# A change to a kernel

A Trainium2 kernel in raw Bass. Each change is traced through the code before it is run; then its result is given, and at the end why.

## The inputs

From the reference program:

~~~python
D_MODEL = 1024
BATCH = 1
SEQ = 512
DEPTH = 1
DEC_BATCH = 8
DEC_SEQ = 1
PAST_LEN = 2048
PAGE_SIZE = 128
HEAD_DIM = 64
N_HEADS = D_MODEL // HEAD_DIM
N_KV = 4
HPG = N_HEADS // N_KV
CMP_STRIDE = 16
CMP_BLOCK = 2 * CMP_STRIDE
CMP_HIDDEN = HEAD_DIM
SEL_BLOCK = 64
N_SELECT = 16
WINDOW = 512
Q_BLOCK = 128
S5_WIDTH = D_MODEL // 2
S5_CH = 16
S5_GROUPS = S5_WIDTH // S5_CH
S5_STATE = 64
D_FF = 4 * D_MODEL
D_Q = N_HEADS * HEAD_DIM
D_KV = N_KV * HEAD_DIM
D_IN = D_Q + 6 * D_KV + 3 * N_HEADS + S5_WIDTH + 2 * D_MODEL
SPLITS = [D_Q, D_Q + 6 * D_KV, D_Q + 6 * D_KV + 3 * N_HEADS, D_Q + 6 * D_KV + 3 * N_HEADS + S5_WIDTH]
EPS = 1e-6
NEG = -1e30
FORCE = 1e4
WIN_CACHE = min(WINDOW, PAST_LEN)
N_PAGES = PAST_LEN // PAGE_SIZE
N_PHYS = DEC_BATCH * N_PAGES + max(1, (DEC_BATCH * N_PAGES) // 4)
kernel_name = 'nsa_s5_gated_hybrid_step'
~~~

The reference program's inputs, by name, type and shape:

~~~text
x_prompt: float32 [1, 512, 1024]
x_sample: float32 [8, 1, 1024]
cache_kv_cmp: float32 [160, 128, 2, 4, 64]
cache_kv_slc: float32 [160, 128, 2, 4, 64]
state_kv_win: float32 [8, 512, 2, 4, 64]
state_s5: float32 [8, 32, 64, 2]
page_table: int32 [8, 16]
norm_mix_pre: float32 [1024]
norm_mix_post: float32 [1024]
norm_mlp_pre: float32 [1024]
norm_mlp_post: float32 [1024]
w_in: float32 [1024, 5168]
cmp_pe_k: float32 [32, 64]
cmp_w1_k: float32 [32, 64, 64]
cmp_w2_k: float32 [64, 64]
cmp_pe_v: float32 [32, 64]
cmp_w1_v: float32 [32, 64, 64]
cmp_w2_v: float32 [64, 64]
s5_a_re: float32 [32, 64]
s5_a_im: float32 [32, 64]
s5_log_dt: float32 [32]
s5_b_re: float32 [32, 64, 16]
s5_b_im: float32 [32, 64, 16]
s5_c_re: float32 [32, 16, 64]
s5_c_im: float32 [32, 16, 64]
s5_d: float32 [512]
s5_w_glu: float32 [512, 512]
s5_b_glu: float32 [512]
w_branch_nsa: float32 [1024, 1024]
w_branch_s5: float32 [512, 1024]
w_out: float32 [1024, 1024]
w_mlp_up: float32 [1024, 4096]
w_mlp_down: float32 [4096, 1024]
~~~

## The kernel

This version passes the check below. Parts that the changes do not touch are left out, as marked.

~~~python
from contextlib import ExitStack
import numpy as np
import concourse.bass as bass
from concourse import mybir
ALU = mybir.AluOpType
ACT = mybir.ActivationFunctionType
AX = mybir.AxisListType.X
F32 = mybir.dt.float32
BF16 = mybir.dt.bfloat16
I32 = mybir.dt.int32
P = 128
D = 1024
KD = D // P
T = 512
TT = T // P
NB = 8
NT = T + NB
# ... lines 18 to 21 left out
NG, HPG, DH = 4, 4, 64
# ... lines 23 to 36 left out
NCOL = NK + NB
# ... lines 38 to 51 left out
NS = 3
CO_ID = 0
# ... lines 54 to 98 left out
W_OUT, W_UP = 16, 20
SU += [(kind, c, x) for kind, c in MLP_SEQ for x in range(4)]
W_END = len(SU) - 4
# ... lines 102 to 163 left out
def build(nc, a):
    with ExitStack() as ctx:
        def sb(name, shape, dt=F32):
            return ctx.enter_context(nc.sbuf_tensor(name, shape, dt))
        def sem(name):
            return ctx.enter_context(nc.semaphore(name))
# ... lines 170 to 174 left out
        QO = sb("QO", [P, 2 * KD * NT])
        KVU = sb("KVU", [P, 12 * NT])
        kvs = sb("kvs", [NB, 3 * KVW])
        R = sb("R", [P, 17920])
# ... lines 179 to 185 left out
        ident = consts[:, CO_ID:CO_ID + P]
# ... lines 187 to 191 left out
        gT = tiny(2 * KD).rearrange("p (w k) -> p w k", w=2)
# ... lines 193 to 200 left out
        ssq, rstd = tiny(5), tiny(5)
        epsb = tiny(1)
# ... lines 203 to 214 left out
        pmx = tiny(4)
        PS = ctx.enter_context(nc.psum_tensor("PS", [P, 8, 512], F32))
# ... lines 217 to 240 left out
        yg_ready = sem("yg_ready")
        ssq_ready = sem("ssq_ready")
# ... lines 243 to 257 left out
        ends_full = sem("ends_full")
        ends_free = sem("ends_free")
# ... lines 260 to 266 stand in the diff
        keys_pool = [sem(f"keys_pool{i}") for i in range(7)]
        kt_ready = sem("kt_ready")
        qm_zero = sem("qm_zero")
        qm_ready = sem("qm_ready")
# ... lines 271 to 277 stand in the diff
        w1_in = sem("w1_in")
        xt_full = sem("xt_full")
# ... lines 280 to 320 left out
        tu_ready = sem("tu_ready")
        tm_ready = sem("tm_ready")
# ... lines 323 to 328 stand in the diff
        ws_ready = sem("ws_ready")
        pr_full = sem("pr_full")
        pr_copied = sem("pr_copied")
        pr_added = sem("pr_added")
        mid_ready = sem("mid_ready")
        sum_ready = sem("sum_ready")
        yt_full = sem("yt_full")
        yt_sq = sem("yt_sq")
# ... lines 337 to 360 left out
        UC = QO[:, KD * NT:KD * NT + NST * UCW].rearrange("p (i k) -> p i k", i=NST)
        KPS = QO[:, 6464:6976].rearrange("p (i c) -> p i c", i=NST)
        DI = QO[:, 6976:7488].rearrange("p (i c) -> p i c", i=NST)
        I4 = QO[:, 7488:7520]
        STS = QO[:, 4160:4416].rearrange("p (c r) -> p c r", r=2)
        STP = QO[0:NST, 4416:4672].rearrange("p (c r) -> p c r", r=2)
        nat = QO[0:NST, 3120:3504].rearrange("p (k c) -> p k c", k=3)
        ldt2 = QO[0:NST, 3504:3506]
        gnat = QO[0:2 * KD, 3520:3648]
# ... lines 370 to 376 stand in the diff
        EXT = (PS[:, 6, :], KVU[:, 1040:1552])
        BAS = KVU[:, 4 * NT:4 * NT + 2048].rearrange("p (r i t) -> p r i t", r=2, i=NST)
        st0 = KVU[:, 0:256]
        zst = QO[:, 6224:6224 + 2 * NT].rearrange("p (s t) -> p s t", s=2)
        kst = QO[:, 7264:8288].rearrange("p (s t c) -> p s t c", s=2, t=TT)
# ... lines 382 to 387 left out
        XT = QO[:, 6224:8272].rearrange("p (s c) -> p s c", s=4)
# ... lines 389 to 398 left out
        SA = QO[:, 4160:6209]
        SAT = SA[:, 0:2048].rearrange("p (x a t) -> p a x t", a=4, t=32)
        SW = R[:, 13921:14434]
# ... lines 402 to 413 left out
        PTA = R[:, 1536:4096].rearrange("p (g c) -> p g c", c=P)
# ... lines 415 to 423 left out
        PTPC = [R[:, c:c + 512].rearrange("p (g c) -> p g c", g=NG) for c in (14784, 15296, 15808, 1024)]
        PCF = [R[:, c:c + 512].rearrange("p (h n) -> p h n", n=32) for c in (15968, 16796, 17308, 3072)]
        PCP = [x[:, :, 0:NCP] for x in PCF]
        sgl = R[:, 0:4 * NT].rearrange("p (k t) -> p k t", t=NT)
        RES = [KVU[:, 2 * NT * j:2 * NT * j + 2 * NT].rearrange("p (s t) -> p s t", s=2) for j in range(4)]
        mT = R[:, 14 * NT:22 * NT].rearrange("p (k t) -> p k t", t=NT)
        zo = R[:, 0:8 * NT].rearrange("p (k t) -> p k t", t=NT)
        TO = R[:, 4160:7280].rearrange("p (i k t) -> p i k t", i=3, k=4)
# ... lines 432 to 438 stand in the diff
        TF = R[:, 8320:11440].rearrange("p (i k t) -> p i k t", i=3, k=4)
        TH = R[:, 11440:14560].rearrange("p (i k t) -> p i k t", i=3, k=4)
        WSB = [R[:, 14560:16608], QO[:, 0:2048], QO[:, 5 * D:7 * D]]
        CXB = [[R[:, c:c + HALF] for c in (16608, 16868, 17128, 17388)],
               [QO[:, c:c + HALF] for c in (2048, 2308, 2568, 2828)],
               [R[:, c:c + HALF] for c in (4160, 4420, 4680, 4940)],
               [KVU[:, c:c + HALF] for c in (4160, 4420, 4680, 5760)]]
        def weight_sums(w):
            ws = WSB[0 if w % 2 == 0 else 1 if w < W_OUT else 2].rearrange("p (i k c) -> p i k c", i=4, k=4)
            return [ws[:, j, 0:2] if SU[w][0] == "s5" else ws[:, j] for j in range(4)]
        def unit_work(w):
            return CXB[0 if w % 2 == 0 else 1 if w < W_OUT else 2 if w < W_UP else 3]
        yacc = KVU[:, 0:KD * NT].rearrange("p (k t) -> p k t", t=NT)
        ytp = R[:, 0:TT * D].rearrange("p (t d) -> p t d", d=D)
        yts = R[0:NB, 8320:8320 + D]
        def unit_blocks(w):
            kind, c, x = SU[w]
            lo, hi = slice(0, HALF), slice(HALF, NT)
            if w < W_OUT:
                dst = RES[("ga", "gb", "na", "s5").index(kind)]
                return dst[:, 0, lo], dst[:, 0, hi], dst[:, 1, lo], dst[:, 1, hi]
            dst = zo if kind == "out" else F[:, c % 2] if kind == "up" else yacc
            return dst[:, 2 * x, lo], dst[:, 2 * x, hi], dst[:, 2 * x + 1, lo], dst[:, 2 * x + 1, hi]
        YT_AFTER = {W_OUT + 1: (0, (0, 1)), W_OUT + 2: (0, (2, 3)), W_OUT + 3: (0, (6, 7)),
                    W_END + 1: (1, (0, 1)), W_END + 2: (1, (2, 3)), W_END + 3: (1, (6, 7))}
        YT_INSIDE = {W_OUT + 3: (0, (4, 5)), W_END + 3: (1, (4, 5))}
        NONE = (0, ())
        YT_BASE = (W_OUT, W_END)
        def yt_tiles(table, w):
            g, tiles = table.get(w, NONE)
            return [(g, m) for m in tiles]
# ... lines 470 to 528 left out
        CW = [(0, NB, 0, kind) for kind in range(2)]
# ... lines 530 to 551 left out
        def scale_probs(eng, n, i, x, j, c0):
# ... lines 553 to 555 left out
            S = PP[:, n % 2, j, c0:c0 + P * (t + 1)]
# ... lines 557 to 566 left out
        def _(sp):
            sp.dma_start(consts[:, 0:P], a["consts"][:, 0:P]).then_inc(consts_in, 16)
            for t in range(TT):
                sp.dma_start(xtm[:, t, :], a["x_prompt"][0, P * t:P * t + P, :]).then_inc(x_in[t], 16)
            sp.dma_start(xtm[0:NB, TT, :], a["x_sample"].rearrange("b o d -> (b o) d")).then_inc(x_in[TT], 16)
# ... lines 572 to 607 left out
            for n, (kind, arg, count, _) in enumerate(PLAN):
# ... lines 609 to 612 left out
                S = slab(n)
                done = slab_in[n % NS]
                if kind == "win":
                    c0, w = arg
                    sp.dma_start(S[:, 0:KD * w].rearrange("p (k c) -> p k c", c=w),
                                 wq[:, :, c0:c0 + w]).then_inc(done, 16)
# ... lines 619 to 630 left out
                elif kind == "q":
                    dst = S.rearrange("p (k h j d) -> p k h j d", k=KD, h=HPG, j=2)
                    for j in range(2):
                        for h in range(HPG):
                            c0 = ((2 * arg[0] + j) * HPG + h) * DH
                            sp.dma_start(dst[:, :, h, j, :], wq[:, :, c0:c0 + DH]).then_inc(done, 16)
                    if n == 1:
                        state_load()
                elif kind == "cmp":
                    for s_ in kv_store:
                        sp.wait_ge(s_, 16)
                    for q in range(4):
                        sp.dma_start(S[32 * q:32 * q + 32, 0:2048], a["kv_cmp_prompt"].rearrange(
                            "o (n q s) k g d -> q (o n) (s k g d)", q=4, s=4)[q]).then_inc(done, 16)
                    key_loads(14, 15)
                elif kind == "winrows":
                    kv, bh = arg
                    dst = S.rearrange("p (b g c) -> p b g c", b=4, g=4)
                    for b4 in range(4):
                        src = a["state_kv_win"][4 * bh + b4 if kv else 2 * b4 + bh].rearrange("(g t) k x d -> t k g (x d)", t=P)[:, kv]
                        sp.dma_start(dst[:, b4], src).then_inc(done, 16)
                elif kind == "vpage":
                    dst = S.rearrange("p (x c) -> p x c", x=16)
                    for x in range(16):
                        at = slab_page(arg, x)
                        v = sp.value_load(pages[0:1, at:at + 1], min_val=0, max_val=N_PHYS - 1)
                        sp.dma_start(dst[:, x, :], slc[bass.DynSlice(v, 1)].rearrange("o t c -> (o t) c")
                                     [:, 256:512]).then_inc(done, 16)
                elif kind == "glu":
                    sp.dma_start(S[:, 0:2048].rearrange("p (k c) -> p k c", k=4),
                                 a["s5_w_glu"].rearrange("(k p) c -> p k c", p=P)).then_inc(done, 16)
                elif kind == "gate":
                    dst = S.rearrange("p (w k c) -> p w k c", w=2, c=2 * P)
                    for w in range(2):
                        c0 = C_GM + w * D + 2 * P * arg[0]
                        sp.dma_start(dst[:, w], wq[:, :, c0:c0 + 2 * P]).then_inc(done, 16)
                elif kind == "branch":
                    c0 = 2 * P * arg[0]
                    dst = S[:, 0:2048].rearrange("p (k c) -> p k c", c=2 * P)
                    wn = a["w_branch_nsa"].rearrange("(q j h d) c -> q j d h c", q=2, j=2, h=HPG)
                    for q in range(2):
                        for j in range(2):
                            sp.dma_start(dst[64 * j:64 * j + 64, 4 * q:4 * q + 4, :],
                                         wn[q, j][:, :, c0:c0 + 2 * P]).then_inc(done, 16)
                    sp.dma_start(S[:, 2048:3072].rearrange("p (k c) -> p k c", c=2 * P),
                                 a["w_branch_s5"].rearrange("(k p) c -> p k c", p=P)[:, :, c0:c0 + 2 * P]
                                 ).then_inc(done, 16)
                elif kind == "out":
                    sp.dma_start(S.rearrange("p (k c) -> p k c", c=512),
                                 a["w_out"].rearrange("(k p) c -> p k c", p=P)[:, :, 512 * arg[0]:512 * arg[0] + 512]
                                 ).then_inc(done, 16)
                elif kind == "up":
                    sp.dma_start(S.rearrange("p (k c) -> p k c", c=512),
                                 a["w_mlp_up"].rearrange("(k p) c -> p k c", p=P)
                                 [:, :, D * arg[0] + 512 * arg[1]:D * arg[0] + 512 * arg[1] + 512]).then_inc(done, 16)
                elif kind == "down":
                    sp.dma_start(S.rearrange("p (k c) -> p k c", c=512),
                                 a["w_mlp_down"].rearrange("(k p) c -> p k c", p=P)
                                 [:, KD * arg[0]:KD * arg[0] + KD, 512 * arg[1]:512 * arg[1] + 512]).then_inc(done, 16)
        ROWS = [P] * TT + [NB]
# ... lines 691 to 693 left out
        def _(pool):
            n_ch = [0]
            def link(ins):
                n_ch[0] += 1
                ins.then_inc(pool_ch, 1)
                pool.wait_ge(pool_ch, n_ch[0])
# ... lines 700 to 756 left out
            for n, (kind, arg, _, count) in enumerate(PLAN):
# ... lines 758 to 760 left out
                b, half = arg
                for c in range(2):
                    pool.indirect_dma_start(
                        slab(n)[:, 2048 * c:2048 * c + 2048], None, cmp_rows, bass.IndirectOffsetOnAxis(
                            ap=row_cmp[:, 4 * b + 2 * half + c:4 * b + 2 * half + c + 1], axis=0)).then_inc(rows_in[n % NS], 16)
# ... lines 766 to 776 left out
                ins.then_inc(as_p, 1)
            pool.dma_start(a["kv_win_sample"][:, 0:WIN - 1].rearrange("b t k g d -> b (t k g d)"),
# ... lines 779 to 787 stand in the diff
                    G(C12, u2, p5, ALU.add).then_inc(mid_ready, 1)
                    pool.wait_ge(pr_added, 5 * w + 3)
                    G(C22, u3, p5, ALU.add).then_inc(sum_ready, 1)
                    continue
                pool.wait_ge(pr_added, 5 * w - 5)
                G(C11, C11, q1, ALU.add)
                G(C22, C22, p5, ALU.add)
                pool.wait_ge(pr_added, 5 * w + 1)
                link(G(C12, C12, p5, ALU.add))
                G(C12, C12, u2, ALU.add).then_inc(mid_ready, 1)
# ... lines 798 to 803 stand in the diff
            n_ch = [0]
            def link(ins):
                n_ch[0] += 1
                ins.then_inc(act_ch, 1)
                act.wait_ge(act_ch, n_ch[0])
            def root(c0, c1, rows):
                return nc.scalar.activation(ssq[0:rows, c0:c1], ssq[0:rows, c0:c1], ACT.Sqrt, scale=1.0 / D,
                                            bias=epsb[0:rows, :])
            def rms(src, junk_, ready):
                for t, r in enumerate(ROWS):
                    ready(t)
                    link(nc.scalar.activation(junk_[0:r, :], src[0:r, t, :], ACT.Square,
                                              accum_out=ssq[0:r, t:t + 1]))
                    root(t, t + 1, r).then_inc(root_ready, 1)
            for k, name in enumerate(("s5_a_re", "s5_a_im")):
                act.dma_start(nat[:, k, :], a[name].rearrange("(i g) n -> i (g n)", g=2)).then_inc(par_in, 16)
            act.dma_start(ldt2, a["s5_log_dt"].rearrange("(i g) -> i g", g=2)).then_inc(par_in, 16)
            for w, name in enumerate(("norm_mix_pre", "norm_mlp_pre")):
                act.dma_start(gnat[KD * w:KD * w + KD, :], a[name].rearrange("(k p) -> k p", p=P)).then_inc(gains_in, 16)
            act.wait_ge(par_in, 16 * N_PAR)
            nc.scalar.activation(nat[:, 2, :].rearrange("p (g n) -> p g n", g=2),
                                 ldt2.unsqueeze(2).to_broadcast([NST, 2, N5]), ACT.Copy).then_inc(nat_ready, 1)
# ... lines 826 to 828 left out
            rms(xtm, junk, lambda t: act.wait_ge(x_in[t], 16))
# ... lines 830 to 832 left out
            nc.scalar.activation(sh, ang2, ACT.Sin, scale=0.5).then_inc(trig_ready, 1)
            for r, name in enumerate(("s5_c_re", "s5_c_im")):
# ... lines 835 to 837 left out
            def chunk_copies(ii):
# ... lines 839 to 845 left out
                nc.scalar.activation(UC[96:128, ii::4, NB + NK:UCW], uT[rows, :, T:NT],
                                     ACT.Copy).then_inc(chunks_ready, 1)
# ... lines 848 to 857 left out
            for u, unit in enumerate(UNITS):
# ... lines 859 to 861 left out
                if kind == "gemm" and unit[4][0] != "gn":
                    to = unit[4]
                    scale = 1.0
                    if to[0] == "u":
                        dst = uT[:, to[1], :]
                    elif to[0] == "q":
                        dst = qT[:, to[1], :]
                        scale = DH ** -0.5
                    elif to[1] > 0 and to[2] < 2:
                        act.wait_ge(kt_ready, 2)
                        dst = kT[:, 2 * (to[1] - 1) + to[2], :]
                    else:
                        dst = zst[:, to[2] % 2, :]
# ... lines 875 to 879 left out
                elif kind == "tr":
# ... lines 881 to 883 left out
                    if c > 0 and m >= 2:
                        dst = vtm[:, :, 256 * (c - 1) + P * (m - 2):256 * (c - 1) + P * (m - 1)]
                    else:
                        dst = kst[:, nkv % 2]
                    nc.scalar.activation(kvs[:, KVW * c + P * m:KVW * c + P * m + P], pr[0:NB, 1, 0:P], ACT.Copy)
                    nc.scalar.activation(dst, pr[:, 0, :].rearrange("p (t c) -> p t c", t=TT),
                                         ACT.Copy).then_inc(pair_free, 1)
# ... lines 891 to 893 left out
                    act.dma_start(out, dst).then_inc(kv_store[nkv % 4], 16)
# ... lines 895 to 904 left out
                elif kind == "ct":
# ... lines 906 to 908 left out
                    src = pr[:, 0, :].rearrange("p (i g c) -> p g i c", g=2, c=C5)
                    for g in range(2):
                        rows = slice(64 * g, 64 * g + 64)
                        nc.scalar.activation(C0P[rows, r, :, 16 * g:16 * g + 16], src[rows, g], ACT.Copy,
                                             scale=-1.0 if r else 1.0)
# ... lines 914 to 916 left out
                elif kind == "y":
                    ii = unit[1]
                    rows = slice(32 * ii, 32 * ii + 32)
                    src = pr[:, :, 0:2 * NCOL].rearrange("p h (m k) -> p h m k", m=2)
# ... lines 921 to 956 left out
            def xt_evac(r, w):
# ... lines 958 to 961 left out
                nc.scalar.activation(XT[:, r % 4, 0:w], PS[:, bank, 0:w], ACT.Copy).then_inc(xt_ready, 1)
# ... lines 963 to 985 left out
            for v in range(10):
# ... lines 987 to 995 left out
                if v < 9:
                    dst = PTPC[v] if v < 4 else PTA[:, 4 * v - 16:4 * v - 12, :]
# ... lines 998 to 1003 left out
            for n in range(NTK + 3):
                if 2 <= n <= NTK + 1:
# ... lines 1006 to 1010 left out
                    nc.scalar.activation(blocks(m, PTP[:, m % 2, 0, :], P * (t + 1)),
                                         blocks(m, PS[:, 5, :], P * (t + 1)), ACT.Copy).then_inc(at_a, 1)
# ... lines 1013 to 1020 left out
                if n >= 3 and TASKS[n - 3][3] == 1:
                    act.wait_ge(ao_full, n - 2)
                    nx = TASKS[n - 3][4]
                    nc.scalar.activation(out_block(n - 3), PS[:, 7, 0:P * nx].rearrange("p (x c) -> p x c", x=nx),
                                         ACT.Copy).then_inc(ao_free, 1)
# ... lines 1026 to 1031 left out
            def gates(w):
                if 0 <= w < W_OUT and SU[w][0] in ("ga", "gb"):
                    act.wait_ge(pr_added, 5 * w + 5)
# ... lines 1035 to 1044 stand in the diff
                        nc.scalar.activation(sqj[:, t, :], bank_of("t", g, m)[:, P * t:P * t + P], ACT.Square,
                                             accum_out=sqm[:, t, m:m + 1])
                    nc.scalar.activation(sqj[0:NB, TT, :], bank_of("s", g, m)[0:NB, 0:P], ACT.Square,
                                         accum_out=sqm[0:NB, TT, m:m + 1]).then_inc(yt_sq, 1)
            for w in range(len(SU)):
                q1, p5 = unit_work(w)[0:2]
                if w >= 2:
                    act.wait_ge(pr_added, 5 * (w - 1))
                    act.wait_ge(sum_ready, w - 1)
                for i, to in ((1, q1), (2, p5)):
                    act.wait_ge(pr_full, 7 * w + i)
                    nc.scalar.activation(to, product_of(w, i), ACT.Copy).then_inc(pr_copied, 1)
                gates(w - 1)
                if w == W_OUT:
                    act.wait_ge(pr_added, 5 * W_OUT)
                    act.wait_ge(sum_ready, W_OUT)
                    act.dma_start(x1[:, 0:TT, :], a["x_prompt"].rearrange("o (t p) d -> p (o t) d", p=P)
                                  ).then_inc(x2_in, 16)
# ... lines 1063 to 1081 stand in the diff
                    act.dma_start(a["y_sample"].rearrange("b o d -> (b o) d"), x1[0:NB, TT, :]).then_inc(stores, 16)
            act.wait_ge(stores, 16 * 8)
        @block.vector
        def _(dve):
            n_ch = [0]
            def link(ins):
                n_ch[0] += 1
                ins.then_inc(dve_ch, 1)
# ... lines 1090 to 1096 stand in the diff
                        w = ROWS[t]
                        dve.wait_ge(xnt_full, v + 1)
                        V.tensor_tensor(hT[:, 4 * half:4 * half + 4, P * t:P * t + w],
                                        PS[:, 4 + v % 4, 0:4 * w].rearrange("p (k c) -> p k c", k=4),
                                        gains[:, 4 * half:4 * half + 4].unsqueeze(2).to_broadcast([P, 4, w]),
                                        ALU.mult).then_inc(xnt_free, 1)
# ... lines 1103 to 1115 stand in the diff
                evac(4)
            dve.wait_ge(par_full, 1)
            V.tensor_copy(par3, PS[:, 0, 0:3 * NST]).then_inc(par_ready, 1)
            dve.wait_ge(gains_full, 1)
            V.tensor_copy(gflat, PS[:, 1, 0:2 * KD]).then_inc(gains_ready, 1)
# ... lines 1121 to 1124 left out
            link(V.tensor_scalar(s5t, ang, 1.0 / TWO_PI, None, ALU.mult))
            link(V.tensor_scalar(s5t, s5t, RND, RND, ALU.add, ALU.subtract))
# ... lines 1127 to 1133 stand in the diff
            link(V.tensor_tensor(abr, mag, cs, ALU.mult))
            link(V.tensor_tensor(abi, mag, sn, ALU.mult))
# ... lines 1136 to 1139 left out
            link(V.reciprocal(den, den))
# ... lines 1141 to 1309 left out
            def permute(w):
                if w >= len(CW):
                    return
                k, b, half, kind = CW[w]
# ... lines 1314 to 1433 left out
            V.reduce_max(dmx[:, 1:2], pmx, AX, negate=True).then_inc(samax, 1)
# ... lines 1435 to 1454 left out
            for n in range(NTK + 2):
                if n < NTK:
# ... lines 1457 to 1459 left out
                    S = PS[:, bank:bank + 2, :]
                    if nx == 2:
                        S = S.rearrange("p j (x c) -> p (j x) c", x=2)
# ... lines 1463 to 1466 left out
                if 1 <= n <= NTK:
# ... lines 1468 to 1470 left out
                    V.reciprocal(ainv[:, k:k + 2 * nx], asm[:, k:k + 2 * nx]).then_inc(as_rec, 1)
# ... lines 1472 to 1492 left out
            def weight_sum(w, i):
                n, A11, A12, A21, A22 = unit_weights(w)
                S1, S2, S3, S4 = weight_sums(w)
                if i == 0:
# ... lines 1497 to 1499 left out
                    link(V.tensor_tensor(S1, A21, A22, ALU.add))
# ... lines 1501 to 1513 left out
            def row_scales(which):
                dve.wait_ge(yt_sq, KD * which + KD)
                V.tensor_reduce(ssq[:, 0:TT], sqm[:, 0:TT, :], AX, ALU.add)
# ... lines 1517 to 1523 stand in the diff
                                       ALU.mult, ALU.add).then_inc(x1_ready, 1)
            dve.wait_ge(ao_free, NTK // 2)
# ... lines 1526 to 1538 left out
            ins.then_inc(ot_done, 1)
            dve.wait_ge(ot_done, 1)
            token_sums(oT, TO).then_inc(to_ready, 1)
# ... lines 1542 to 1548 stand in the diff
                V.tensor_tensor(sample, bank_of("s", g, m)[0:NB, 0:P], gain[0:NB, c], ALU.mult)
                V.tensor_tensor(prompt, bank_of("t", g, m).rearrange("p (t c) -> p t c", t=TT),
                                gain[:, c].unsqueeze(1).to_broadcast([P, TT, P]), ALU.mult).then_inc(yg_ready, 1)
# ... lines 1552 to 1560 left out
            for w, (kind, c, x) in enumerate(SU):
# ... lines 1562 to 1564 left out
                def add_product(i, to, other):
                    dve.wait_ge(pr_full, 7 * w + i)
                    V.tensor_tensor(to, product_of(w, i), other, ALU.add).then_inc(pr_added, 1)
# ... lines 1568 to 1576 left out
                dve.wait_ge(pr_added, 5 * w + 1)
# ... lines 1578 to 1581 left out
                if w in (W_OUT + 1, W_END + 1):
                    dve.wait_ge(gain_in, 16 if w < W_UP else 32)
# ... lines 1584 to 1588 left out
                else:
                    dve.wait_ge(pr_added, 5 * w + 3)
                add_product(7, C21, C21 if adds_up(w) else u3)
                dve.wait_ge(pr_added, 5 * w + 5)
# ... lines 1593 to 1603 left out
                if w < W_OUT:
                    merge(kind, x)
                if w == W_OUT - 2:
                    V.tensor_tensor(TH[:, 0], mT[:, 0:4, HALF:NT], mT[:, 0:4, 0:HALF], ALU.subtract
                                    ).then_inc(tm_ready, 1)
                if w == W_OUT - 1:
# ... lines 1610 to 1615 left out
                for g, m in yt_tiles(YT_AFTER, w):
                    yt_gain(g, m)
# ... lines 1618 to 1637 stand in the diff
                    pe.wait_ge(xn_ready, first // 2 + t + 1)
# ... lines 1639 to 1646 stand in the diff
                    pe.wait_ge(pair_free, u - 1)
            def gemm(u, lhs, rhs, w=P):
                n = len(lhs)
                for hf in range(2):
                    for k in range(n):
                        ins = M(pair(u)[0:w, hf, 0:HALF], lhs[k], rhs[k][:, HALF * hf:HALF * hf + HALF],
                                start=(k == 0), stop=(k == n - 1))
                return ins
            def back(u, src, w=P):
                for t in range(TT):
                    tp(pair(u)[:, 0, w * t:w * t + w], src[0:w, P * t:P * t + P], w)
                return tp(pair(u)[0:NB, 1, 0:w], src[0:w, T:NT], w)
# ... lines 1659 to 1661 left out
            for k in range(3):
                ins = tp(PS[:, 0, NST * k:NST * k + NST], nat[:, k, :], NST)
# ... lines 1664 to 1670 stand in the diff
                if unit[0] == "gemm":
                    last_of[SLAB[unit[1]]] = u
            def projection(u, unit):
# ... lines 1674 to 1676 left out
                if kind == "gemm":
# ... lines 1678 to 1681 left out
                    S = slab(n)[:, 0:KD * width].rearrange("p (k c) -> p k c", c=width)
                    ins = gemm(u, [S[:, k, P * m:P * m + w] for k in range(KD)], [hT[:, k, :] for k in range(KD)], w)
# ... lines 1684 to 1688 left out
                if kind == "tr":
                    c, m = unit[1:]
                    src = kT[:, 2 * (c - 1) + m, :] if c > 0 and m < 2 else zst[:, m % 2, :]
                    ins = back(u, src)
                elif kind == "trg":
                    for t in range(TT):
                        tp(pr[:, 0, 48 * t:48 * t + 48], gsT[:, P * t:P * t + P], 48)
                    ins = tp(pr[0:NB, 1, 0:48], gsTs[0:48, :], 48)
                elif kind == "ft":
                    _, ri, q = unit
                    pe.wait_ge(bb_ready, 1)
                    for i in range(8):
                        ins = tp(pr[:, i // 4, P * (i % 4):P * (i % 4) + P], FP[:, ri, 8 * q + i, :])
# ... lines 1702 to 1791 left out
            def layer1(w):
                k, b, half, kind = CW[w]
# ... lines 1794 to 1838 left out
            def head_probs(v):
# ... lines 1840 to 1842 left out
                if v < 9:
                    for g in range(4):
                        if v < 4:
                            src = PCF[v][:, 4 * g:4 * g + 4, :].rearrange("p h n -> p (h n)")
                        elif v < 8:
                            src = SA[:, P * (4 * v - 16 + g):P * (4 * v - 16 + g) + P]
                        else:
                            src = SW[:, P * g:P * g + P]
# ... lines 1851 to 1859 left out
            def key_t(r):
# ... lines 1861 to 1865 left out
                S = slab(n).rearrange("p (b g c) -> p b g c", b=4, g=4)
# ... lines 1867 to 1902 left out
            M(PS[:, 5, 65:66], PERM, gd[:, 1:2], start=True, stop=True).then_inc(selx_full, 1)
# ... lines 1904 to 1947 left out
            def decode_values(kind, bh, q):
# ... lines 1949 to 1960 left out
                S = slab(n).rearrange("p (b g c) -> p b g c", b=4, g=4)
# ... lines 1962 to 1990 left out
            S = slab(n)[:, 0:2048].rearrange("p (k c) -> p k c", k=4)
# ... lines 1992 to 1998 left out
            for bh in range(2):
                ins = tp(PS[0:DH, 5, P * bh:P * bh + P], OS[:, bh, :])
# ... lines 2001 to 2003 left out
            def wait_bank(*use):
# ... lines 2005 to 2010 left out
                elif what == "p":
                    pe.wait_ge(pr_added, 5 * w + i - 2)
# ... lines 2013 to 2028 stand in the diff
                    wait_bank("s", g, m)
                    for t in range(TT):
                        tp(bank_of("t", g, m)[:, P * t:P * t + P], src[:, m, P * t:P * t + P])
# ... lines 2032 to 2038 stand in the diff
                if kind in ("ga", "gb", "up"):
                    B, TB = hT, TH
                elif kind == "na":
                    B, TB = oT, TO
                    pe.wait_ge(to_ready, 1)
                elif kind == "s5":
                    B, TB = uT, TU
                    pe.wait_ge(tu_ready, 1)
                elif kind == "out":
                    B, TB = mT, TH
                    pe.wait_ge(mix_ready, 2)
                else:
                    B, TB = F[:, c % 2], TH if c == 3 else TF
# ... lines 2052 to 2057 left out
                product(w, 1, A11, B11)
                pe.wait_ge(ws_ready, w + 1)
                if w in (0, W_UP):
                    pe.wait_ge(th_ready, 1 if w == 0 else 2)
                if w == W_OUT:
# ... lines 2063 to 2065 left out
                product(w, 2, S1, TB[:, 0])
                if w == W_OUT:
                    pe.wait_ge(tm_ready, 2)
                product(w, 3, S2, TB[:, 1])
                if w == W_OUT:
                    pe.wait_ge(mix_ready, 4)
                product(w, 4, S4, B22)
                if w == W_OUT:
                    pe.wait_ge(tm_ready, 4)
                product(w, 5, S3, B12)
                yt_backs(yt_tiles(YT_INSIDE, w))
# ... lines 2077 to 2087 stand in the diff
          "s5_a_re", "s5_a_im", "s5_log_dt", "s5_b_re", "s5_b_im", "s5_c_re", "s5_c_im", "s5_d", "s5_w_glu",
          "s5_b_glu", "w_branch_nsa", "w_branch_s5", "w_out", "w_mlp_up", "w_mlp_down"]
KVS = (2, NG, DH)
OUTPUTS = [("y_prompt", (1, T, D)), ("y_sample", (NB, 1, D)),
# ... lines 2092 to 2111 left out
~~~

## The check

Each version is built for the chip and then run in the instruction-level simulator with its race detector on. The run must end, and the outputs must be finite and agree with the reference within bounds. A version can fail by a data race, a semaphore race, a deadlock, NaN or inf, wrong values, a read of memory that it has not written, or a refusal by the build. The simulator fills memory that was never written with NaN and refuses most reads of bytes that still belong to an earlier tile.

## Change 1, to the kernel above

~~~diff
--- before.py
+++ after.py
@@ -260,7 +260,6 @@
         h_ready = sem("h_ready")
         gp_ready = sem("gp_ready")
         tables_done = sem("tables_done")
-        out_ready = sem("out_ready")
         lag_ready = sem("lag_ready")
         toe_ready = sem("toe_ready")
         keys_sp = [sem(f"keys_sp{i}") for i in range(7)]
@@ -271,7 +270,6 @@
         qp_zero = sem("qp_zero")
         k_done = sem("k_done")
         sa_ready = sem("sa_ready")
-        sw_read = sem("sw_read")
         kv_store = [sem(f"kv_store{i}") for i in range(4)]
         stores = sem("stores")
         copies = sem("copies")
@@ -323,6 +321,8 @@
         gain_in = sem("gain_in")
         x2_in = sem("x2_in")
         x1_ready = sem("x1_ready")
+        x1s_ready = sem("x1s_ready")
+        ys_scaled = sem("ys_scaled")
         f_ready = sem("f_ready")
         th_ready = sem("th_ready")
         tf_ready = sem("tf_ready")
@@ -370,7 +370,7 @@
         bld = R[:, 0:512].rearrange("p (r i c) -> p r i c", r=2, i=NST)
         bwk = R[:, 512:1536].rearrange("p (r i c) -> p r i c", r=4, i=NST)
         xtm = KVU[:, 0:5 * D].rearrange("p (t d) -> p t d", d=D)
-        xn = QO[:, 0:2 * D].rearrange("p (s d) -> p s d", s=2)
+        diag = QO[:, 0:2 * P].rearrange("p (s c) -> p s c", s=2)
         junk = QO[:, 2 * D:3 * D]
         pgf, pgr = QO[:, 7520:7648], QO[:, 7648:7680]
         W5 = [R[:, 14848:14848 + T]] + [QO[:, c:c + T] for c in (6464, 6976, 7488)]
@@ -432,7 +432,7 @@
         TU = R[:, 2080:3640].rearrange("p (i k t) -> p i k t", i=3, k=2)
         ytm = KVU[:, 0:5 * D].rearrange("p (t d) -> p t d", d=D)
         x1 = QO[:, 0:5 * D].rearrange("p (t d) -> p t d", d=D)
-        xn2 = QO[:, 5 * D:7 * D].rearrange("p (s d) -> p s d", s=2)
+        diag2 = QO[:, 5 * D:5 * D + 2 * P].rearrange("p (s c) -> p s c", s=2)
         gain = QO[:, 7 * D:8 * D]
         sqj = KVU[:, 5 * D:5 * D + 5 * P].rearrange("p (t c) -> p t c", t=5)
         F = R[:, 0:2 * KD * NT].rearrange("p (s k t) -> p s k t", s=2, k=KD)
@@ -779,9 +779,16 @@
                            a["state_kv_win"][:, 1:WIN].rearrange("b t k g d -> b (t k g d)")
                            ).then_inc(copies, 16)
             G = nc.gpsimd.tensor_tensor
+            def sample_add(which, y):
+                if which == 0:
+                    pool.wait_ge(x2_in, 32)
+                pool.wait_ge(ys_scaled, which + 1)
+                G(x1[0:NB, TT, :], x1[0:NB, TT, :], y, ALU.add).then_inc(x1s_ready, 1)
             for w in range(len(SU)):
                 q1, p5, u2, u3 = unit_work(w)
                 C11, C12, C21, C22 = unit_blocks(w)
+                if w == W_UP:
+                    sample_add(0, ytm[0:NB, TT, :])
                 pool.wait_ge(pr_copied, 2 * w + 2)
                 if not adds_up(w):
                     pool.wait_ge(pr_added, 5 * w + 1)
@@ -798,6 +805,7 @@
                 pool.wait_ge(pr_added, 5 * w + 3)
                 G(C22, C22, u3, ALU.add)
                 G(C21, C21, u3, ALU.add).then_inc(sum_ready, 1)
+            sample_add(1, yts)
             pool.wait_ge(copies, 16)
         @block.scalar
         def _(act):
@@ -1035,10 +1043,16 @@
                     act.wait_ge(sum_ready, w + 1)
                     g = RES[("ga", "gb").index(SU[w][0])]
                     nc.scalar.activation(g, g, ACT.Sigmoid).then_inc(sig_ready, 1)
+            def sample_scale(which, y):
+                act.wait_ge(ssq_ready, 2 * which + 2)
+                nc.scalar.activation(y, y, ACT.Copy, scale=rstd[0:NB, TT:5]).then_inc(ys_scaled, 1)
             def row_squares(tiles):
                 for g, m in tiles:
                     done = KD * g + m
-                    act.wait_ge(yg_ready, done + 1)
+                    if m < KD - 2:
+                        act.wait_ge(yg_ready, done + 1)
+                    else:
+                        act.wait_ge(yt_full, done + 1)
                     if done:
                         act.wait_ge(yt_sq, done)
                     for t in range(TT):
@@ -1063,19 +1077,23 @@
                     act.dma_start(x1[0:NB, TT, :], a["x_sample"].rearrange("b o d -> (b o) d")).then_inc(x2_in, 16)
                     act.dma_start(gain, a["norm_mix_post"].rearrange("(o d) -> o d", o=1).to_broadcast([P, D])
                                   ).then_inc(gain_in, 16)
+                if w == W_OUT + 1:
+                    nc.scalar.activation(pmx[:, 0:1], epsb, ACT.Sqrt)
                 row_squares(yt_tiles(YT_INSIDE, w) + yt_tiles(YT_AFTER, w))
                 if w == W_UP - 1:
                     act.wait_ge(ssq_ready, 1)
                     root(0, TT, P)
                     root(TT, TT + 1, NB).then_inc(root_ready, 1)
-                    rms(x1, R[:, 0:D], lambda t: act.wait_ge(x1_ready, t + 1))
+                    sample_scale(0, ytm[0:NB, TT, :])
+                    rms(x1, R[:, 0:D], lambda t: act.wait_ge(x1_ready, t + 1) if t < TT else act.wait_ge(x1s_ready, 1))
                     act.dma_start(gain, a["norm_mlp_post"].rearrange("(o d) -> o d", o=1).to_broadcast([P, D])
                                   ).then_inc(gain_in, 16)
-            act.wait_ge(ssq_ready, 2)
+            act.wait_ge(ssq_ready, 3)
             root(0, TT, P)
             root(TT, TT + 1, NB).then_inc(root_ready, 1)
+            sample_scale(1, yts)
             for t in range(5):
-                act.wait_ge(x1_ready, 6 + t)
+                act.wait_ge(x1_ready if t < TT else x1s_ready, 5 + t if t < TT else 2)
                 if t < TT:
                     act.dma_start(a["y_prompt"][0, P * t:P * t + P, :], x1[:, t, :]).then_inc(stores, 16)
                 else:
@@ -1090,7 +1108,7 @@
                 dve.wait_ge(dve_ch, n_ch[0])
             V = nc.vector
             V.memset(epsb, EPS).then_inc(eps_ready, 1)
-            def pre_norm(first, src, dst, gains, roots, make=None):
+            def pre_norm(first, scales, gains, roots, make=None):
                 def evac(t):
                     for half in range(2):
                         v = first + 2 * t + half
@@ -1103,13 +1121,13 @@
                 if make:
                     make(0)
                 for t, r in enumerate(ROWS):
-                    if make and t + 1 < len(ROWS):
+                    if make and t + 1 < TT:
                         make(t + 1)
                     dve.wait_ge(root_ready, roots + t + 1)
                     link(V.reciprocal(rstd[0:r, t:t + 1], ssq[0:r, t:t + 1]))
                     if t >= 2:
                         dve.wait_ge(xnt_full, first + 2 * (t - 1))
-                    V.tensor_scalar(dst[0:r, t % 2, :], src[0:r, t, :], rstd[0:r, t:t + 1], None,
+                    V.tensor_scalar(scales[0:r, t % 2, 0:r], ident[0:r, 0:r], rstd[0:r, t:t + 1], None,
                                     ALU.mult).then_inc(xn_ready, 1)
                     if t:
                         evac(t - 1)
@@ -1127,7 +1145,7 @@
             link(V.scalar_tensor_tensor(ang2, s5t, -6.28125, ang, ALU.mult, ALU.add))
             link(V.scalar_tensor_tensor(ang2, s5t, -(TWO_PI - 6.28125), ang2, ALU.mult, ALU.add))
             V.tensor_scalar(ang2, ang2, 3.1415925, -3.1415925, ALU.min, ALU.max).then_inc(ang_ready, 1)
-            pre_norm(0, xtm, xn, gT[:, 0, :], 0)
+            pre_norm(0, diag, gT[:, 0, :], 0)
             dve.wait_ge(trig_ready, 1)
             link(V.tensor_tensor(s5t, sh, sh, ALU.mult))
             link(V.tensor_scalar(cs, s5t, -2.0, 1.0, ALU.mult, ALU.add))
@@ -1517,7 +1535,8 @@
                 V.tensor_reduce(ssq[0:NB, TT:5], sqm[0:NB, TT:5, :], AX, ALU.add).then_inc(ssq_ready, 1)
                 dve.wait_ge(root_ready, 6 + 6 * which)
                 V.reciprocal(rstd[:, 0:TT], ssq[:, 0:TT])
-                link(V.reciprocal(rstd[0:NB, TT:5], ssq[0:NB, TT:5]))
+                V.reciprocal(rstd[0:NB, TT:5], ssq[0:NB, TT:5]).then_inc(ssq_ready, 1)
+                dve.wait_ge(ssq_ready, 2 * which + 2)
             def add(t):
                 r = ROWS[t]
                 V.scalar_tensor_tensor(x1[0:r, t, :], ytm[0:r, t, :], rstd[0:r, t:t + 1], x1[0:r, t, :],
@@ -1542,7 +1561,10 @@
             dve.wait_ge(os5_ready, 4)
             token_sums(uT, TU, 2).then_inc(tu_ready, 1)
             def yt_gain(g, m):
-                dve.wait_ge(yt_full, KD * g + m + 1)
+                if m < KD - 2:
+                    dve.wait_ge(yt_full, KD * g + m + 1)
+                else:
+                    dve.wait_ge(yt_sq, KD * g + m + 1)
                 c = slice(P * m, P * m + P)
                 sample = yts[:, c] if g else ytm[0:NB, TT, c]
                 prompt = ytp[:, :, c] if g else ytm[:, 0:TT, c]
@@ -1618,20 +1640,19 @@
                 if w == W_UP - 1:
                     row_scales(0)
                     dve.wait_ge(x2_in, 32)
-                    pre_norm(10, x1, xn2, gT[:, 1, :], 6, add)
+                    pre_norm(10, diag2, gT[:, 1, :], 6, add)
                     dve.wait_ge(xnt_free, 20)
                     token_sums(hT, TH).then_inc(th_ready, 1)
             row_scales(1)
-            for t, r in enumerate(ROWS):
-                y = ytp[:, t, :] if t < TT else yts
-                V.scalar_tensor_tensor(x1[0:r, t, :], y, rstd[0:r, t:t + 1], x1[0:r, t, :],
+            for t in range(TT):
+                V.scalar_tensor_tensor(x1[:, t, :], ytp[:, t, :], rstd[:, t:t + 1], x1[:, t, :],
                                        ALU.mult, ALU.add).then_inc(x1_ready, 1)
         @block.tensor
         def _(pe):
             M = nc.tensor.matmul
             def tp(out, in_, rows=P):
                 return nc.tensor.transpose(out, in_, ident[0:rows, 0:rows])
-            def norm_transposes(first, src):
+            def norm_transposes(first, src, scales):
                 for v0, (t, half) in enumerate(NORM_UNITS):
                     v = first + v0
                     r = ROWS[t]
@@ -1639,8 +1660,9 @@
                     if v >= 4:
                         pe.wait_ge(xnt_free, v - 3)
                     for k in range(4):
-                        ins = tp(PS[:, 4 + v % 4, r * k:r * k + r],
-                                 src[0:r, t % 2, P * (4 * half + k):P * (4 * half + k) + P], r)
+                        ins = M(PS[:, 4 + v % 4, r * k:r * k + r],
+                                src[0:r, t, P * (4 * half + k):P * (4 * half + k) + P], scales[0:r, t % 2, 0:r],
+                                start=True, stop=True)
                     ins.then_inc(xnt_full, 1)
             def open_pair(u):
                 if u >= 2:
@@ -1664,7 +1686,7 @@
             ins.then_inc(par_full, 1)
             pe.wait_ge(gains_in, 32)
             tp(PS[:, 1, 0:2 * KD], gnat, 2 * KD).then_inc(gains_full, 1)
-            norm_transposes(0, xn)
+            norm_transposes(0, xtm, diag)
             pe.wait_ge(xnt_free, 10)
             last_of = {}
             for u, unit in enumerate(UNITS):
@@ -2013,16 +2035,20 @@
                 else:
                     pe.wait_ge(yt_sq, KD * w + i + 1)
                     pe.wait_ge(yg_ready, KD * w + i + 1)
-            def product(w, i, lhs, rhs):
+            def product(w, i, lhs, rhs, inside=()):
                 wait_bank("p", w, i)
                 nk = 2 if SU[w][0] == "s5" else 4
                 for k in range(nk):
+                    if k == 2:
+                        yt_backs(inside)
                     ins = M(product_of(w, i), lhs[:, k, :], rhs[:, k, :], start=(k == 0), stop=(k == nk - 1))
                 ins.then_inc(pr_full, 1)
             def yt_backs(tiles):
                 for g, m in tiles:
                     src = yacc if g else zo
                     if m % 2 == 0:
+                        pe.wait_ge(pr_added, 5 * (YT_BASE[g] + m // 2) + 4)
+                    else:
                         pe.wait_ge(pr_added, 5 * (YT_BASE[g] + m // 2) + 5)
                         pe.wait_ge(sum_ready, YT_BASE[g] + m // 2 + 1)
                     wait_bank("t", g, m)
@@ -2032,7 +2058,7 @@
                     tp(bank_of("s", g, m)[0:NB, 0:P], src[:, m, T:NT]).then_inc(yt_full, 1)
             for w, (kind, c, x) in enumerate(SU):
                 if w == W_UP:
-                    norm_transposes(10, xn2)
+                    norm_transposes(10, x1, diag2)
                     pe.wait_ge(xnt_free, 20)
                 n, A11, A12, A21, A22 = unit_weights(w)
                 S1, S2, S3, S4 = weight_sums(w)
@@ -2077,11 +2103,13 @@
                 if w == 0:
                     pe.wait_ge(ot_done, 1)
                 product(w, 6, A12, B21)
-                product(w, 7, A22, TB[:, 2])
+                after = yt_tiles(YT_AFTER, w)
+                split = 1 if after and after[-1][1] == KD - 1 else 0
+                product(w, 7, A22, TB[:, 2], after[:split])
                 if kind in ("gb", "s5") or w >= W_OUT and x % 2 == 1:
                     pe.wait_ge(pr_full, 7 * w + 7)
                     pe.sem_inc(slab_used, 1)
-                yt_backs(yt_tiles(YT_AFTER, w))
+                yt_backs(after[split:])
 INPUTS = ["x_prompt", "x_sample", "cache_kv_cmp", "cache_kv_slc", "state_kv_win", "state_s5", "page_table",
           "norm_mix_pre", "norm_mix_post", "norm_mlp_pre", "norm_mlp_post", "w_in",
           "cmp_pe_k", "cmp_w1_k", "cmp_w2_k", "cmp_pe_v", "cmp_w1_v", "cmp_w2_v",
~~~

### Trace

1. The hunks, in order.
 - Semaphores `out_ready` and `sw_read` go; `x1s_ready` and `ys_scaled` come.
 - `xn` and `xn2` become the diagonals `diag` (QO 0:256) and `diag2` (QO 5120:5376).
 - Pool gains `sample_add`, before unit W_UP=20 and after the loop.
 - ACT gains `sample_scale`, a Sqrt into `pmx`, a different wait in `row_squares` for m 6 and 7, and new counts on `ssq_ready`, `x1_ready` and `x1s_ready`.
 - DVE `pre_norm` writes scaled identities, `make` stops at TT, `row_scales` increments `ssq_ready` twice, `yt_gain` waits on `yt_sq` for m 6 and 7, and the last loop drops the sample row.
 - PE turns the norm transposes into matmuls by the diagonal, splits the even/odd wait in `yt_backs`, and puts tile 6 inside product 7.

2. Removed names. No printed line uses `out_ready` or `sw_read`. The left-out lines are unchanged by the diff; whether one uses them is not printed. The semaphore total stays the same.

3. Is the matmul the same function? lhsT is `src[0:r, t, 128 columns]` with K=r and M=128; rhs is `scales[0:r, t % 2, 0:r]`. By the Trainium skill's page on TensorE, the result is lhsT.T @ rhs, so column j is row j of src times rstd[j]. For t=4, r=8 gives K=8, N=8, and DVE has written exactly `diag[0:8, 0, 0:8]`. Four starts in one bank write disjoint columns and none accumulates, so clearing the written-bits loses nothing. Four by 128 columns fill one bank, 2048 bytes.

4. Does DVE read `ident` before it is loaded? DVE prints no wait on `consts_in` here, but `dve.wait_ge(par_full, 1)` precedes `pre_norm(0, ...)`. `par_full` follows PE transposes of `nat` that themselves read `ident`. The load therefore precedes DVE through PE, provided PE waits on `consts_in` in its left-out opening lines, which its own transposes need.

5. Diagonal slots. t=2 rewrites slot 0 after `xnt_full` reaches first+2, which is both halves of t=0. t=4 waits for first+6, covering t=2. For first=10 these are 12 and 16. PE waits `xn_ready` at 6+t for the second norm; the first left the count at 5. These agree.

6. PE now reads `xtm` (KVU) and `x1` directly. The load of `xtm` reaches PE through `x_in`, ACT's square, `root_ready`, DVE and `xn_ready`. Could KVU be reused while PE reads? DVE leaves `pre_norm` through evac(4), which needs every `xnt_full`; PE and everything behind its gemms come later. Other early writers of KVU sit in left-out lines, so their waits cannot be tested here.

7. `ssq_ready` and rstd. For which=0 the values are 1 (reduce) and 2 (reciprocal); for which=1 they are 3 and 4. ACT waits 1, 2, 3, 4 in that order, and DVE alone increments. DVE overwrites `rstd[0:8, 4]` in `pre_norm` at t=4. Could that precede ACT's read? It waits root_ready 11, the root of rms tile 4, which ACT issues after x1s_ready 1, itself after ys_scaled 1. The scale has been read by then.

8. `root_ready` counts: five in the first norm, 6 from the post-norm, 7 to 11 from rms, 12 last. `row_scales` waits 6 and 12. Closed.

9. Sample row. ACT scales `ytm[0:8, TT]` after ssq_ready 2, which follows all DVE gains on DVE's FIFO. Pool waits x2_in 32 (both x1 loads) and ys_scaled 1, then adds SBUF operands, legal for GpSimd. ACT's square waits x1s_ready 1; PE reads the row after xn_ready 10, behind that square. `unit_work(21)` uses KVU 4160 onwards, over the same ytm row. Can ACT write it before pool has read it? ACT waits pr_full 148, and PE only gets there after `xnt_free` 20, which follows t=4, hence x1s_ready 1. Ordered.

10. Cycle test at that point: pool at w=20 waits ACT; ACT waits ssq_ready 2; DVE waits yt_sq 8; PE's tile 7 waits sum_ready 20, which pool gave in w=19. `sample_add(0)` comes after that increment, so the cycle does not close.

11. End: x1_ready is 4 after the second norm, so ACT's 5+t for t 0..3 meets 5 to 8; y_sample waits x1s_ready 2. `sample_add(1)` waits ys_scaled 2. `yts` is gained before ssq_ready 4. Sound.

12. Swapped order on tiles 6 and 7. ACT waits yt_full 7, squares, increments yt_sq to 7; DVE then gains tile 6. ACT on tile 7 waits yt_full 8 and yt_sq 7. Neither engine waits the other in reverse: tile 5's yg_ready 6 comes from a DVE gain that needs yt_full only. The two engines never share tile 6's banks at once. PE's reuse in `wait_bank` still waits both counts. For g=1 the same with 8 added.

13. Early even tile. At w=19, tile 6 is `zo[:, 6]`, that is C11 and C12. `wait_bank("p", w, i)` fixes adds as 5w+i-2, so 5w+4 is product 6. C12 gets u2 and p5 from pool at `mid_ready`. Product 6 is A12·B21, the last term of C11; the product 4 term belongs to C12 and falls at 5w+2. The row is complete at 5w+4 if product 4's left-out add waits mid_ready, which it must to accumulate onto it. C21 and C22 still wait 5w+5 and sum_ready.

14. Tile 6 inside product 7. At k=2 PE waits pr_added 5w+4; product 6's pr_full is already issued, so DVE can reach it. Would `wait_bank("t", 0, 6)` need product 7's add, or a gain of tile 4 that DVE issues after it? The bank table and DVE's inside position are left out. Eight banks and issue order p5, t4, s4, t5, s5, p6, p7, t6 would leave t6 with an older bank, but that is not printed. Transposes into a different bank do not disturb product 7's written-bits. nk is 4 for "out" and "down", so k=2 is reached.

15. `pmx` Sqrt at w=17: DVE's `reduce_max` of pmx lies far earlier in DVE's queue than the pr_added ACT has waited for, and epsb was read by earlier roots. ACT.Copy with a [8,1] scale fits the ScalarE page, which allows per-partition scale operands.

16. Weighing: no printed line fails. The riskiest new access is the transpose of tile 6 inside product 7, closed by `pe.wait_ge(pr_added, 5 * (YT_BASE[g] + m // 2) + 4)`; its bank and early KVU writers remain unseen. The forecast is a pass.

Verdict before the run: it passes the check (chance of passing: 79 in 100).

### Result

The version passed the check. It also gave the right result on a Trainium2 chip.

## Why change 1 passed

A near version failed with a data race:

~~~text
PsumBankConflict: PSUM bank conflict (core 0): Activation READ(PS) and the earlier DVE READ(PS) both use PSUM bank 6, partitions 0-31, and nothing orders them: the earlier instruction is DVE instruction #964 and engine Activation is only synchronized with DVE instructions through #953.
Prior Instruction I-7341 : DVE TensorTensor out=[dt.float32@KVU_set:[[6240, 128], [1024, 4], [1, 128]]] in=[dt.float32@PS_set+3072:[[4096, 128], [1, 512]], dt.float32@QO_set+7168:[[8320, 128], [0, 4], [1, 128]]] op=AluOpType.mult  update:S[yg_ready]++1
[cut]
~~~

From that version to this one:

~~~diff
--- before.py
+++ after.py
@@ -1050,5 +1050,8 @@
                 for g, m in tiles:
                     done = KD * g + m
-                    act.wait_ge(yt_full, done + 1)
+                    if m < KD - 2:
+                        act.wait_ge(yg_ready, done + 1)
+                    else:
+                        act.wait_ge(yt_full, done + 1)
                     if done:
                         act.wait_ge(yt_sq, done)
@@ -1559,5 +1562,8 @@
             token_sums(uT, TU, 2).then_inc(tu_ready, 1)
             def yt_gain(g, m):
-                dve.wait_ge(yt_full, KD * g + m + 1)
+                if m < KD - 2:
+                    dve.wait_ge(yt_full, KD * g + m + 1)
+                else:
+                    dve.wait_ge(yt_sq, KD * g + m + 1)
                 c = slice(P * m, P * m + P)
                 sample = yts[:, c] if g else ytm[0:NB, TT, c]
@@ -2030,8 +2036,10 @@
                     pe.wait_ge(yt_sq, KD * w + i + 1)
                     pe.wait_ge(yg_ready, KD * w + i + 1)
-            def product(w, i, lhs, rhs):
+            def product(w, i, lhs, rhs, inside=()):
                 wait_bank("p", w, i)
                 nk = 2 if SU[w][0] == "s5" else 4
                 for k in range(nk):
+                    if k == 2:
+                        yt_backs(inside)
                     ins = M(product_of(w, i), lhs[:, k, :], rhs[:, k, :], start=(k == 0), stop=(k == nk - 1))
                 ins.then_inc(pr_full, 1)
@@ -2096,9 +2104,11 @@
                     pe.wait_ge(ot_done, 1)
                 product(w, 6, A12, B21)
-                product(w, 7, A22, TB[:, 2])
+                after = yt_tiles(YT_AFTER, w)
+                split = 1 if after and after[-1][1] == KD - 1 else 0
+                product(w, 7, A22, TB[:, 2], after[:split])
                 if kind in ("gb", "s5") or w >= W_OUT and x % 2 == 1:
                     pe.wait_ge(pr_full, 7 * w + 7)
                     pe.sem_inc(slab_used, 1)
-                yt_backs(yt_tiles(YT_AFTER, w))
+                yt_backs(after[split:])
 INPUTS = ["x_prompt", "x_sample", "cache_kv_cmp", "cache_kv_slc", "state_kv_win", "state_s5", "page_table",
           "norm_mix_pre", "norm_mix_post", "norm_mlp_pre", "norm_mlp_post", "w_in",
~~~

The easiest place to break is the shared read of each post-norm tile: DVE multiplies it by the gain in `yt_gain` while ACT squares it in `row_squares`, both from the same PSUM bank. The PSUM page of the Trainium skill decides the case: two engines on one bank and quadrant collide, a ScalarE read with a VectorE read included. The message applies the same rule.

In the near version both engines waited only for PE: `act.wait_ge(yt_full, done + 1)` and `dve.wait_ge(yt_full, KD * g + m + 1)`. Nothing ordered one against the other. The reported DVE read takes `PS_set+3072`, which is 6 × 512, bank 6. It writes KVU from column 0 with gain column 0, so it is group 0, tile 0.

In the passing version a chain orders each tile. For m below 6, DVE goes first and ACT waits `act.wait_ge(yg_ready, done + 1)`. That covers the tile reported, since the DVE instruction there carries `yg_ready`++1. For m of 6 and 7, ACT goes first and DVE waits `dve.wait_ge(yt_sq, KD * g + m + 1)`.

The two directions make no cycle: tile 5's gain needs only `yt_full` 6, and ACT squares tile 6 on `yt_full` 7. How the near version runs on a chip is not run.

The trace in hindsight. The forecast was right. Step 12 decided it: it follows ACT then DVE on tiles 6 and 7 and finds no reverse wait. It only touches the other half, through "tile 5's yg_ready 6", and does not say that `yg_ready` keeps the two engines apart on tiles 0 to 5, where the near version failed. Steps 2, 4, 6, 13 and 14 rested on left-out lines: the removed names, PE's opening waits, early KVU writers, product 4's add, and the bank table. Step 14's listing of banks by age is a guess. The pass settles these doubts for the simulator; the chip run gave the right result as well.

To carry over. When a change lets two of ACT, DVE and PE start on a PSUM tile at the same signal, check that one of them waits on the other's completion for every tile index, even if both only read.
